# A change to a kernel

A Trainium2 kernel in Tile. Each change is traced through the code before it is run; then its result is given, and at the end why.

## The inputs

From the reference program:

~~~python
D_MODEL = 1024
BATCH = 1
SEQ = 256
DEPTH = 1
GRID_W = 64
CTX_LEN = 256
N_HEADS_M = 4
HEAD_DIM_M = 128
W_M = N_HEADS_M * HEAD_DIM_M
N_HEADS_H = 4
HEAD_DIM_H = 128
W_H = N_HEADS_H * HEAD_DIM_H
CONV_K = 3
CHUNK_M = 64
CHUNK_H = 32
N_EXPERTS = 32
TOP_K = 4
D_EXPERT = D_MODEL
SWIGLU_LIMIT = 7.0
SWIGLU_ALPHA = 1.702
MOE_BLOCK = 256
EPS = 1e-6
SPLIT_SIZES = (2 * W_M, W_M, W_M, W_H, W_H, W_H, 2 * W_H, D_MODEL, D_MODEL, 4 * N_HEADS_M)
SPLIT_POINTS = tuple(np.cumsum(SPLIT_SIZES)[:-1].tolist())
N_IN = int(sum(SPLIT_SIZES))
kernel_name = 'hybrid_mlstm_hgrn2_moe_dit'
_drawn_inputs = setup_inputs
def setup_inputs(seed: int = 0) -> dict:
    key = jax.random.key(seed)
    ks = jax.random.split(key, 32)
    nrm = jax.random.normal
    D, F, E, H = D_MODEL, D_EXPERT, N_EXPERTS, N_HEADS_M
    i_bias = 0.1 * nrm(ks[10], (DEPTH, 2, H))
    f_bias = 3.0 + 3.0 * jax.random.uniform(ks[11], (DEPTH, 2, H))
    b_in = jnp.concatenate([0.02 * nrm(ks[12], (DEPTH, N_IN - 4 * H)),
                            jnp.concatenate([i_bias, f_bias], axis=1).reshape(DEPTH, 4 * H)], axis=-1)
    return {
        'x': nrm(ks[0], (BATCH, SEQ, D)),
        'c': nrm(ks[1], (BATCH, D)),
        'ctx': nrm(ks[2], (BATCH, CTX_LEN, D)),
        'c_ctx': nrm(ks[3], (D,)),
        'w_ada': 0.5 * D ** -0.5 * nrm(ks[4], (DEPTH, D, 6 * D)),
        'b_ada': 0.02 * nrm(ks[5], (DEPTH, 6 * D)),
        'norm_mix_pre': 1.0 + 0.05 * nrm(ks[6], (DEPTH, D)),
        'norm_mix_post': 1.0 + 0.05 * nrm(ks[7], (DEPTH, D)),
        'norm_ffn_pre': 1.0 + 0.05 * nrm(ks[8], (DEPTH, D)),
        'norm_ffn_post': 1.0 + 0.05 * nrm(ks[9], (DEPTH, D)),
        'w_in': D ** -0.5 * nrm(ks[13], (DEPTH, D, N_IN)),
        'b_in': b_in,
        'conv_w': (CONV_K * CONV_K) ** -0.5 * nrm(ks[14], (DEPTH, CONV_K, CONV_K, 2 * W_M)),
        'lb_raw': 0.1 * nrm(ks[15], (DEPTH + 1, 2, W_H)),
        'm_norm': 1.0 + 0.05 * nrm(ks[16], (DEPTH, W_M)),
        'h_norm': 1.0 + 0.05 * nrm(ks[17], (DEPTH, W_H)),
        'w_pa': W_M ** -0.5 * nrm(ks[18], (DEPTH, W_M, D)),
        'w_pb': W_H ** -0.5 * nrm(ks[19], (DEPTH, W_H, D)),
        'w_out': D ** -0.5 * nrm(ks[20], (DEPTH, D, D)),
        'w_router': D ** -0.5 * nrm(ks[21], (DEPTH, D, E)),
        'b_router': 0.01 * nrm(ks[22], (DEPTH, E)),
        'w_gu': D ** -0.5 * nrm(ks[23], (DEPTH, E, D, 2 * F)),
        'b_gu': 0.02 * nrm(ks[24], (DEPTH, E, 2 * F)),
        'w_dn': F ** -0.5 * nrm(ks[25], (DEPTH, E, F, D)),
        'b_dn': 0.02 * nrm(ks[26], (DEPTH, E, D)),
    }
def setup_inputs(seed=0):
    import zlib
    import numpy as np
    out = dict(_drawn_inputs(seed))
    spreads = {}
    factors = {'norm_ffn_post': 3.786, 'lb_raw': 8.0, 'b_router': 4.083, 'b_gu': 8.0, 'b_dn': 8.0}
    for name, (base, spread) in spreads.items():
        noise = np.random.default_rng([zlib.crc32(name.encode()), seed]).standard_normal(out[name].shape)
        drawn = base * np.exp(spread * noise) if base else spread * noise
        out[name] = __import__('jax').numpy.asarray(drawn.astype(out[name].dtype))
    for name, factor in factors.items():
        out[name] = (out[name] * factor).astype(out[name].dtype)
    return out
~~~

## The kernel

This version passes the check below. Parts that the changes do not touch are left out, as marked.

~~~python
from contextlib import ExitStack
import concourse.bass as bass
import concourse.tile as tile
from concourse import mybir
from concourse._compat import with_exitstack
F32 = mybir.dt.float32
F32R = mybir.dt.float32r
BF = mybir.dt.bfloat16
I32 = mybir.dt.int32
U32 = mybir.dt.uint32
AF = mybir.ActivationFunctionType
OP = mybir.AluOpType
AX = mybir.AxisListType
PSUM = bass.MemoryType.PSUM
P = 128
D = 1024
KB = 8
T = 256
NTOK = 512
HM = 4
E = 32
CAP = 64
EPS = 1e-6
BIG = 30000.0
NEG = -1e30
LEVELS = (64, 32, 16, 8, 4, 2, 1)
NTERM = 11
MQ, MK, MV, MO = 0, 512, 1024, 1536
HQ, HI, HG, HF = 2048, 2560, 3072, 3584
GA, GB, MG = 4608, 5632, 6656
C_ID, C_TRI, C_IOT, C_ROW, C_CM = 0, 128, 256, 320, 352
C_LM = C_CM + 256
NCONST = C_LM + NTERM * 32
def _constants():
    import numpy as np
    c = np.zeros((P, NCONST), np.float32)
    p = np.arange(P)
    c[:, C_ID:C_ID + P] = np.eye(P)
    c[:, C_CM:C_CM + P] = np.where(p[:, None] <= p[None, :], 0.0, NEG)
    c[:, C_CM + P:C_CM + 2 * P] = np.where(p[:, None] >= p[None, :], 0.0, NEG)
    s = (p % 32)[:, None]
    t = np.arange(32)[None, :]
    term = 0
    for b in LEVELS[2:]:
        same = s // (2 * b) == t // (2 * b)
        c[:, C_LM + 32 * term:][:, :32] = same & (s % (2 * b) < b) & (t % (2 * b) >= b)
        c[:, C_LM + 32 * (term + 1):][:, :32] = same & (s % (2 * b) >= b) & (t % (2 * b) < b)
        term += 2
    c[:, C_LM + 32 * term:][:, :32] = s == t
    c[:, C_TRI:C_TRI + P] = p[:, None] < p[None, :]
    c[:, C_IOT:C_IOT + 64] = np.arange(64)[None, :]
    c[:, C_ROW:C_ROW + 32] = np.arange(32)[None, :]
    return c
@with_exitstack
def layer_kernel(ctx: ExitStack, tc, x, c, ctxt, c_ctx, w_ada, b_ada, n_mix_pre, n_mix_post, n_ffn_pre,
                 n_ffn_post, w_in, b_in, conv_w, lb_raw, m_norm, h_norm, w_pa, w_pb, w_out, w_router,
                 b_router, w_gu, b_gu, w_dn, b_dn, consts, out, dbg=None):
    nc = tc.nc
    x, ctxt, out = x[0], ctxt[0], out[0]
    w_ada, b_ada, w_in, b_in, conv_w = w_ada[0], b_ada[0], w_in[0], b_in[0], conv_w[0]
    w_pa, w_pb, w_out, w_router, b_router = w_pa[0], w_pb[0], w_out[0], w_router[0], b_router[0]
    w_gu, b_gu, w_dn, b_dn = w_gu[0], b_gu[0], w_dn[0], b_dn[0]
    def show(name, ap):
        if dbg is not None and name in dbg:
            nc.gpsimd.dma_start(dbg[name], ap)
    def pool(name, space=None, stack=ctx):
        kw = {} if space is None else {"space": space}
        return stack.enter_context(tc.tile_pool(name=name, bufs=1, reuse_waits="tile", **kw))
    def bcast_rows(vec, n):
        return bass.AP(tensor=vec.tensor, offset=vec.offset, ap=[[0, P], [1, n]])
    cp = pool("cp")
    keep = pool("keep")
    ident = cp.tile([P, P], F32, name="ident")
    tri = cp.tile([P, P], BF, name="tri")
    onb = cp.tile([P, P], BF, name="onb")
    idb = cp.tile([P, P], BF, name="idb")
    iot = cp.tile([P, CAP], F32, name="iot")
    ecol = cp.tile([P, E], F32, name="ecol")
    wr_sb = cp.tile([P, KB, E], F32, name="wr_sb")
    br_sb = cp.tile([P, E], F32, name="br_sb")
    eps = cp.tile([P, 1], F32, name="eps")
    yss = cp.tile([P, 16], F32, name="yss")
    nwt = cp.tile([P, 32], F32, name="nwt")
    nc.vector.memset(eps, EPS)
    nc.vector.memset(onb, 1.0)
    B_ADA, N_PRE, CV, CCTX, B_IN = 0, 48, 56, 64, 72
    CONV, LB, MN, HN = 0, 72, 88, 92
    g2n = keep.tile([P, D], F32, name="g2n")
    xr = keep.tile([P, 4 * D], F32, name="xr")
    x1, h2 = (xr[:, i * 2 * D:(i + 1) * 2 * D].rearrange("p (c d) -> p c d", c=2) for i in range(2))
    hmh = keep.tile([P, 4 * 512], F32, name="hmh")
    h_m, h_h = (hmh[:, i * D:(i + 1) * D].rearrange("p (c f) -> p c f", c=2) for i in range(2))
    xs = hmh.rearrange("p (k t) -> p k t", k=KB)
    pst = ExitStack()
    psm = pool("psm", PSUM, pst)
    front = ExitStack()
    fp = pool("fp", stack=front)
    qT = fp.tile([P, HM, T], F32, name="qT")
    kT = fp.tile([P, HM, NTOK], F32, name="kT")
    img = [fp.tile([P, 6, 66], F32, name=f"img{i}") for i in range(2)]
    cim = fp.tile([P, 258], F32, name="cim")
    xh = fp.tile([P, KB, NTOK], F32R, name="xh")
    xl = fp.tile([P, KB, NTOK], F32R, name="xl")
    msk = fp.tile([P, NCONST - C_CM], F32, name="msk")
    cmask = msk[:, 0:256].rearrange("p (d t) -> p d t", d=2)
    lmask = msk[:, 256:].rearrange("p (n t) -> p n t", t=32)
    cols = fp.tile([P, 124], F32, name="cols")
    cols2 = fp.tile([P, 96], F32, name="cols2")
    mgb = fp.tile([P, 2], F32, name="mgb")
    wmg = fp.tile([P, KB, 16], F32, name="wmg")
    bvi = fp.tile([P, 2, 512], F32, name="bvi")
    shc = fp.tile([P, 2, KB], F32, name="shc")
    scc = fp.tile([P, 2, KB], F32, name="scc")
    lb = fp.tile([P, 8], F32, name="lb")
    olb = fp.tile([P, 8], F32, name="olb")
    nb = fp.tile([P, 8], F32, name="nb")
    ss = fp.tile([P, 4], F32, name="ss")
    cs = fp.tile([P, KB, 32], F32, name="cs")
    csig = fp.tile([P, 16], F32, name="csig")
    ada_sb = fp.tile([P, 2, 512], F32, name="ada_sb")
    ringr, ringh, ringl = [front.enter_context(tc.tile_pool(name=n, bufs=b, side="right", reuse_waits="tile"))
                           for n, b in (("ringr", 2), ("ringh", 2), ("ringl", 2))]
    def raw_tile():
        return ringr.tile([P, 2048], F32, name="w", tag="w")
    st = ExitStack()
    sp = pool("sp", stack=st)
    rows = sp.tile([P, P], F32, name="rows")
    rows2 = sp.tile([P, P], F32, name="rows2")
    x_sb = x1
    mrow = sp.tile([P, 512], F32, name="mrow")
    ada_w = [sp.tile([P, 2048], F32, name=f"aw{k}") for k in range(KB)]
    nc.scalar.dma_start(ident, consts[:, C_ID:C_ID + P])
    nc.scalar.dma_start(rows[56:64], c[0].rearrange("(a b) -> a b", b=P))
    nc.scalar.dma_start(rows[64:72], c_ctx.rearrange("(a b) -> a b", b=P))
    nc.scalar.dma_start(rows[0:48], b_ada.rearrange("(a b) -> a b", b=P))
    nc.scalar.dma_start(rows[48:56], n_mix_pre[0].rearrange("(a b) -> a b", b=P))
    nc.scalar.dma_start(rows[72:124], b_in[0:6656].rearrange("(a b) -> a b", b=P))
    nc.sync.dma_start(x_sb, x.rearrange("(t p) d -> p t d", p=P))
    for k in range(KB):
        nc.sync.dma_start(ada_w[k], w_ada[k * P:(k + 1) * P, 0:2048])
    nc.scalar.dma_start(rows2[0:72], conv_w.rearrange("i j (a b) -> (i j a) b", b=P))
    nc.scalar.dma_start(rows2[72:88], lb_raw.rearrange("l d (a b) -> (l d a) b", b=P))
    nc.scalar.dma_start(rows2[88:92], m_norm[0].rearrange("(a b) -> a b", b=P))
    nc.scalar.dma_start(rows2[92:96], h_norm[0].rearrange("(a b) -> a b", b=P))
    for t_ in (mgb, ada_sb, cs):
        nc.vector.memset(t_, 0.0)
    for i in range(2):
        nc.gpsimd.memset(img[i], 0.0)
    nc.gpsimd.memset(cim, 0.0)
    def ada_load(c0, k):
        w = raw_tile()
        nc.sync.dma_start(w, w_ada[k * P:(k + 1) * P, c0:c0 + 2048])
        return w
    def ada_mm(bank, w, k):
        for j in range(4):
            nc.tensor.matmul(bank[32 * j:32 * j + 32, :], cs[:, k, :], w[:, 512 * j:512 * j + 512],
                             start=(k == 0), stop=(k == KB - 1), skip_group_check=True)
    def mm_bank():
        return psm.tile([P, 512], F32, name="mm", tag="mm", bufs=3)
    def half(w_, k0, nk, c0, n):
        def load():
            w = raw_tile()
            nc.sync.dma_start(w.rearrange("p (k f) -> p k f", f=n),
                              w_[k0 * P:(k0 + nk) * P, c0:c0 + n].rearrange("(k p) f -> p k f", p=P))
            return w
        return load
    def split(w, eng):
        hi = ringh.tile([P, 2048], F32R, name="wh", tag="wh")
        nc.scalar.copy(hi, w)
        lo = ringl.tile([P, 2048], F32R, name="wl", tag="wl")
        eng.tensor_tensor(lo, w, hi.bitcast(F32), op=OP.subtract)
        return hi, lo
    def mm3(o, l_, r_, start, stop):
        nc.tensor.matmul(o, l_[0], r_[0], start=start, stop=False)
        nc.tensor.matmul(o, l_[0], r_[1], start=False, stop=False)
        nc.tensor.matmul(o, l_[1], r_[0], start=False, stop=stop)
    tcol = psm.tile([P, 124], F32, name="tcol", tag="tr", bufs=1)
    nc.tensor.transpose(tcol, rows[0:124], ident[0:124, 0:124])
    nc.vector.tensor_copy(cols, tcol)
    nc.scalar.activation(csig, cols[:, CV:CV + 16], AF.Sigmoid)
    nc.vector.tensor_mul(cs[:, :, 0:2], cols[:, CV:CV + 16].rearrange("p (r k) -> p k r", k=KB),
                         csig.rearrange("p (r k) -> p k r", k=KB))
    tcol2 = psm.tile([P, 96], F32, name="tcol2", tag="O", bufs=1)
    nc.tensor.transpose(tcol2, rows2[0:96], ident[0:96, 0:96])
    nc.vector.tensor_copy(cols2, tcol2)
    nc.vector.tensor_sub(lb, cols2[:, LB:LB + 8], cols2[:, LB + 8:LB + 16])
    nc.scalar.activation(olb, lb, AF.Sigmoid, scale=-1.0)
    nc.scalar.activation(lb, lb, AF.Sigmoid)
    def rstd_of(dst, src, n):
        w = dst.shape[-1]
        a, t = nwt[:, 0:w], nwt[:, 16:16 + w]
        nc.vector.tensor_scalar(a, src, -0.5 / n, -0.5 * EPS, op0=OP.mult, op1=OP.add)
        nc.scalar.activation(dst, src, AF.Ln, bias=eps, scale=1.0 / n)
        nc.scalar.activation(dst, dst, AF.Exp, scale=-0.5)
        nc.vector.tensor_mul(t, dst, dst)
        nc.vector.tensor_mul(t, t, a)
        nc.vector.scalar_tensor_tensor(dst, t, 1.5, dst, op0=OP.add, op1=OP.mult)
    def tokens_T(toks, r, junk):
        sl = ss[:, 2 * r:2 * r + 2]
        for i in range(2):
            nc.scalar.activation(junk, toks[:, i], AF.Square, accum_out=sl[:, i:i + 1])
        rstd_of(sl, sl, D)
        for i in range(2):
            nc.vector.tensor_scalar(toks[:, i], toks[:, i], sl[:, i:i + 1], None, op0=OP.mult)
            for g in range(2):
                tp = psm.tile([P, 4, P], F32, name="tp", tag="A", bufs=2)
                for k in range(4):
                    nc.tensor.transpose(tp[:, k], toks[:, i, (4 * g + k) * P:(4 * g + k + 1) * P], ident)
                dst = xs[:, 4 * g:4 * g + 4, i * P:(i + 1) * P]
                if g == 0:
                    nc.vector.tensor_copy(dst, tp)
                else:
                    nc.scalar.copy(dst, tp)
    def modulate(r):
        for k in range(KB):
            sl = slice(r * T, (r + 1) * T)
            nc.vector.tensor_scalar(xh[:, k, sl], xs[:, k], scc[:, r, k:k + 1], shc[:, r, k:k + 1], op0=OP.mult,
                                    op1=OP.add)
            nc.scalar.activation(xs[:, k], xs[:, k], AF.Identity, scale=scc[:, r, k:k + 1], bias=shc[:, r, k:k + 1])
            nc.vector.tensor_sub(xl[:, k, sl], xs[:, k], xh[:, k, sl].bitcast(F32))
    tokens_T(x_sb, 0, h2[:, 0])
    bank = mm_bank()
    for k in range(KB):
        ada_mm(bank, ada_w[k], k)
    nc.vector.tensor_copy(mrow, bank)
    mt = psm.tile([P, 4, P], F32, name="mt", tag="tr", bufs=1)
    for s in range(4):
        nc.tensor.transpose(mt[:, s], mrow[:, s * P:(s + 1) * P], ident)
    mv_ = mt.rearrange("p s (j r) -> p j s r", r=32)
    sc4 = lambda a: a.rearrange("p (j s) -> p j s", s=4)
    for r in range(2):
        nc.vector.tensor_add(sc4(scc[:, r]), mv_[:, 2:4, :, r], sc4(cols[:, B_ADA + 8:B_ADA + 16]))
        nc.vector.scalar_tensor_tensor(scc[:, r], scc[:, r], 1.0, cols[:, N_PRE:N_PRE + 8], op0=OP.add, op1=OP.mult)
        nc.vector.tensor_add(sc4(shc[:, r]), mv_[:, 0:2, :, r], sc4(cols[:, B_ADA:B_ADA + 8]))
    modulate(0)
    bi = lambda col: cols[:, B_IN + col // P:B_IN + col // P + 1]
    work = []
    sig = []
    def after(instructions):
        stack = ExitStack()
        for i_ in instructions:
            stack.enter_context(tc.issue_after(i_.ins))
        return stack
    def exp_table(instructions):
        with after(instructions):
            ld = nc.scalar.preload_act_table_set("natural_log_exp_and_others")
        return after([ld])
    def step(n=1):
        for _ in range(n):
            while work:
                try:
                    next(work[0])
                    break
                except StopIteration:
                    work.pop(0)
    def blocks_T(n, *evac):
        def run(hi, lo):
            h3, l3 = (a.rearrange("p (k f) -> p k f", k=KB) for a in (hi, lo))
            for j, ev in enumerate(evac):
                def blk(j=j, ev=ev):
                    b = mm_bank()
                    cs_ = slice(j * P, (j + 1) * P)
                    for k in range(KB):
                        mm3(b[:, 0:n], (h3[:, k, cs_], l3[:, k, cs_]), (xh[:, k, 0:n], xl[:, k, 0:n]), k == 0,
                            k == KB - 1)
                    ev(b)
                yield blk
        return run
    def blocks_N(ev):
        def run(hi, lo):
            h3, l3 = (a.rearrange("p (k f) -> p k f", k=KB) for a in (hi, lo))
            for i in range(2):
                def blk(i=i):
                    b = mm_bank()
                    for c2 in range(2):
                        ts_ = slice((2 * i + c2) * P, (2 * i + c2 + 1) * P)
                        for k in range(KB):
                            mm3(b[:, c2 * 256:(c2 + 1) * 256], (xh[:, k, ts_], xl[:, k, ts_]), (h3[:, k], l3[:, k]),
                                k == 0, k == KB - 1)
                    ev(b, i)
                yield blk
        return run
    hg1 = ExitStack()
    hg2 = ExitStack()
    st.close()
    hp = pool("hp", stack=hg1)
    lf = hp.tile([P, 8, NTOK], F32, name="lf")
    kk = hp.tile([P, 8, NTOK], F32, name="kk")
    hq_ = hg2.enter_context(tc.tile_pool(name="hq_", bufs=1, side="right", reuse_waits="tile"))
    hqT = hq_.tile([P, HM, T], F32, name="hqT")
    hi_sb = hq_.tile([P, 4, 512], F32, name="hi_sb")
    scm = [hq_.tile([P, T], F32, name=f"scm{d}") for d in range(2)]
    cons1 = hq_.tile([P, T], F32, name="cons1")
    nc.gpsimd.memset(cons1, 1.0)
    nc.gpsimd.memset(scm[0], 1.0)
    nc.gpsimd.memset(scm[1], 1.0)
    nc.gpsimd.memset(scm[0][:, P:P + 1], 0.0)
    nc.gpsimd.memset(scm[1][:, P - 1:P], 0.0)
    pts = psm.tile([P, 4, P], F32, name="pts")
    nc.vector.memset(pts, 0.0)
    def ev_hq(j):
        def ev(b):
            sg = hq_.tile([P, T], F32, name="sg", tag="sg", bufs=2)
            sig.append(nc.scalar.activation(sg, b[:, 0:T], AF.Sigmoid, bias=bi(HQ + j * P)))
            nc.vector.scalar_tensor_tensor(hqT[:, j], b[:, 0:T], bi(HQ + j * P), sg, op0=OP.add, op1=OP.mult)
        return ev
    def ev_hf(r):
        def ev(b):
            sig.append(nc.scalar.activation(lf[:, r], b, AF.Sigmoid, bias=bi(HF + r * P)))
            sig.append(nc.scalar.activation(kk[:, r], b, AF.Sigmoid, bias=nb[:, r:r + 1], scale=-1.0))
        return ev
    def ev_hi(cc):
        def ev(b, i):
            nc.vector.tensor_add(hi_sb[:, 2 * i:2 * i + 2, cc * 256:(cc + 1) * 256], b.rearrange("p (c f) -> p c f", c=2),
                                 bvi[:, 1:2, cc * 256:(cc + 1) * 256].to_broadcast([P, 2, 256]))
        return ev
    def log_f(r):
        nc.scalar.activation(lf[:, r], lf[:, r], AF.Ln, scale=olb[:, r:r + 1], bias=lb[:, r:r + 1])
        nc.vector.tensor_scalar(kk[:, r], kk[:, r], olb[:, r:r + 1], None, op0=OP.mult)
    def hgrn_head(h):
        q = hqT[:, h]
        rl = (h, 4 + h)
        A = hq_.tile([P, 2, T], F32, name="A", tag="A_", bufs=1)
        nc.vector.tensor_tensor_scan(A[:, 0], scm[0], lf[:, rl[0], 0:T], 0.0, OP.mult, OP.add)
        nc.vector.tensor_tensor_scan(A[:, 1, ::-1], scm[1][:, ::-1], lf[:, rl[1], 0:T][:, ::-1], 0.0, OP.mult, OP.add)
        G = hq_.tile([P, 2, T], F32, name="G", tag="G_", bufs=1)
        nc.gpsimd.memset(G[:, 0, T - 1:T], 0.0)
        nc.gpsimd.memset(G[:, 1, 0:1], 0.0)
        one = cons1[:, 0:T - 1]
        nc.vector.tensor_tensor_scan(G[:, 0, 0:T - 1][:, ::-1], one, lf[:, rl[0], T + 1:NTOK][:, ::-1], 0.0, OP.mult, OP.add)
        nc.vector.tensor_tensor_scan(G[:, 1, 1:T], one, lf[:, rl[1], T:NTOK - 1], 0.0, OP.mult, OP.add)
        nc.scalar.activation(G, G, AF.Exp)
        for d in range(2):
            nc.gpsimd.tensor_tensor(G[:, d], G[:, d], kk[:, rl[d], T:NTOK], op=OP.mult)
        X = xr[:, 0:14 * T].rearrange("p (d l t) -> p d l t", d=2, t=T)
        Y = hq_.tile([P, 2, 4, P], F32, name="Y", tag="Y", bufs=1)
        q2 = q.rearrange("p (c t) -> p c t", c=2)
        ks = hq_.tile([P, T], F32, name="ks", tag="ks", bufs=1)
        nc.gpsimd.tensor_tensor(ks, kk[:, rl[0], 0:T], kk[:, rl[1], 0:T], op=OP.add)
        yield
        for d in range(2):
            qh, kh = (1, 0) if d == 0 else (0, 1)
            for li, B in enumerate(LEVELS):
                a4 = A[:, d].rearrange("p (n u b) -> p n u b", u=2, b=B)
                x4 = X[:, d, li].rearrange("p (n u b) -> p n u b", u=2, b=B)
                n = T // (2 * B)
                ref = a4[:, :, 0, B - 1:B] if d == 0 else a4[:, :, 1, 0:1]
                ref = ref.to_broadcast([P, n, B])
                nc.vector.tensor_sub(x4[:, :, qh], a4[:, :, qh], ref)
                nc.vector.tensor_sub(x4[:, :, kh], ref, a4[:, :, kh])
            nc.scalar.activation(X[:, d], X[:, d], AF.Exp)
            first, last = (0, 1) if d == 0 else (1, 0)
            kc = kk[:, rl[d], 0:T]
            end = A[:, d, P - 1:P] if d == 0 else A[:, d, P:P + 1]
            nc.scalar.activation(Y[:, d, 0:2], A[:, d].rearrange("p (c t) -> p c t", c=2), AF.Exp)
            nc.scalar.activation(Y[:, d, 2], A[:, d, last * P:(last + 1) * P], AF.Exp, bias=end)
            nc.scalar.activation(Y[:, d, 3], A[:, d, first * P:(first + 1) * P], AF.Exp, scale=-1.0, bias=end)
            nc.gpsimd.tensor_tensor(Y[:, d, 0:2], Y[:, d, 0:2], q2, op=OP.mult)
            nc.gpsimd.tensor_tensor(Y[:, d, 2], Y[:, d, 2], q2[:, last], op=OP.mult)
            nc.gpsimd.tensor_tensor(Y[:, d, 3], Y[:, d, 3], kc[:, first * P:(first + 1) * P], op=OP.mult)
            yield
        for d in range(2):
            qh, kh = (1, 0) if d == 0 else (0, 1)
            kc = kk[:, rl[d], 0:T]
            for li, B in enumerate(LEVELS):
                x4 = X[:, d, li].rearrange("p (n u b) -> p n u b", u=2, b=B)
                q4 = q.rearrange("p (n u b) -> p n u b", u=2, b=B)
                k4 = kc.rearrange("p (n u b) -> p n u b", u=2, b=B)
                eng = nc.gpsimd if d == 1 and li >= 3 else nc.vector
                eng.tensor_tensor(x4[:, :, qh], x4[:, :, qh], q4[:, :, qh], op=OP.mult)
                eng.tensor_tensor(x4[:, :, kh], x4[:, :, kh], k4[:, :, kh], op=OP.mult)
        tr = psm.tile([P, 2, 2, P], F32, name="trh", tag="tr", bufs=1)
        for d in range(2):
            for ch in range(2):
                nc.tensor.transpose(tr[:, d, ch], G[:, d, ch * P:(ch + 1) * P], ident)
        kt = hq_.tile([P, 2, 2, P], F32, name="kt", tag="kt", bufs=1)
        nc.scalar.activation(kt, tr, AF.Identity)
        hs = slice(h * P, (h + 1) * P)
        yield
        so = psm.tile([P, 2, P], F32, name="so", tag="O", bufs=1)
        for d in range(2):
            for ch in range(2):
                nc.tensor.matmul(so[:, d], kt[:, d, ch], hi_sb[:, 2 + ch, hs], start=(ch == 0), stop=(ch == 1))
        s0 = hq_.tile([P, 2, P], F32, name="s0", tag="s0", bufs=1)
        nc.scalar.activation(s0, so, AF.Identity)
        nc.tensor.matmul(pts[:, 1], Y[:, 0, 3], Y[:, 0, 1], start=True, stop=True)
        nc.tensor.matmul(pts[:, 2], Y[:, 1, 3], Y[:, 1, 0], start=True, stop=True)
        for ch in range(2):
            blk = pts[:, 3 * ch]
            xl_ = lambda d, li, a, n: X[:, d, li, ch * P + a:ch * P + a + n]
            nc.tensor.matmul(blk[0:64, 64:128], xl_(0, 0, 0, 64), xl_(0, 0, 64, 64), start=True, stop=True)
# ... lines 392 to 398 left out
        pt = hq_.tile([P, 4, P], F32, name="pt", tag="pt", bufs=1)
        nc.scalar.activation(pt, pts, AF.Identity)
        for ch in range(2):
            db = psm.tile([P, NTERM, 32], F32, name="db", tag="A", bufs=2)
# ... lines 403 to 410 left out
            dm = hq_.tile([P, NTERM, 32], F32, name="dm", tag="dm", bufs=1)
            nc.vector.tensor_mul(dm, db, lmask)
            ds_ = hq_.tile([P, 32], F32, name="ds_", tag="ds_", bufs=2)
# ... lines 414 to 418 left out
        for ch in range(2):
            o = psm.tile([P, P], F32, name="ho_", tag="O", bufs=1)
# ... lines 421 to 450 left out
    M = {}
    def mlstm_pool():
        hg1.close()
        M["stack"] = ExitStack()
        mp = M["mp"] = pool("mp", stack=M["stack"])
        M["v"] = mp.tile([P, 4, HM, P + 1], F32, name="v_sb")
        nc.gpsimd.memset(M["v"][:, :, :, P:P + 1], 1.0)
        M["one"] = mp.tile([R36, NTOK], F32, name="cone")
        nc.gpsimd.memset(M["one"], 1.0)
        for n in ("gi", "gf", "ga", "gb"):
            M[n] = mp.tile([R36, NTOK], F32, name=n + "_")
        M["gcol"] = mp.tile([P, 8, R36], F32, name="gcol")
    def gates():
# ... lines 464 to 467 left out
        wz = mp.tile([P, KB, P], F32R, name="wz", tag="wt0")
        wzl = mp.tile([P, KB, P], F32R, name="wzl", tag="wt1")
# ... lines 470 to 498 left out
        tg = psm.tile([P, 8, R36], F32, name="tg", tag="tr", bufs=1)
        for i, src in enumerate((gi, gb_)):
            for ch in range(4):
                nc.tensor.transpose(tg[:, 4 * i + ch], src[:, ch * P:(ch + 1) * P], ident[0:R36, 0:R36])
        nc.scalar.activation(gcol[:, 0:4], tg[:, 0:4], AF.Identity)
        nc.scalar.activation(gcol[:, 4:8], tg[:, 4:8], AF.Exp)
    def silu_qk():
        sg = hq_.tile([P, 2, NTOK], F32, name="csg", tag="Y")
        n_ = 0
        for h in range(HM):
            for a, n, sc in ((qT[:, h], T, float(P) ** -0.5), (kT[:, h], NTOK, None)):
                g = sg[:, n_ % 2, 0:n]
                n_ += 1
                sig.append(nc.scalar.activation(g, a, AF.Sigmoid))
                if sc is None:
                    nc.vector.tensor_mul(a, a, g)
                else:
                    nc.vector.scalar_tensor_tensor(a, a, sc, g, op0=OP.mult, op1=OP.mult)
    def ev_v(cc):
        def ev(b, i):
            bv = bvi[:, 0:1, cc * 256:(cc + 1) * 256].rearrange("p o (h d) -> p o h d", d=P)
            for c2 in range(2):
                nc.vector.tensor_add(M["v"][:, 2 * i + c2, 2 * cc:2 * cc + 2, 0:P],
                                     b[:, c2 * 256:(c2 + 1) * 256].rearrange("p (h d) -> p h d", d=P), bv[:, 0])
        return ev
    def g_col(d, kind, is_ctx, ch, h):
        if d == 0:
            i = ch if is_ctx else 2 + ch
        else:
            i = 2 + ch if is_ctx else ch
        return M["gcol"][:, 4 * kind + i, 32 * d + h:32 * d + h + 1]
    def mlstm_head(h):
        mp, ga_, v_sb = M["mp"], M["ga"], M["v"]
        sA = psm.tile([P, 2, T], F32, name="sA", tag="A", bufs=2)
        sB = psm.tile([P, 2, T], F32, name="sB", tag="A", bufs=2)
# ... lines 534 to 537 left out
        mb = psm.tile([P, 2, T], F32, name="mb", tag="tr", bufs=1)
# ... lines 539 to 542 left out
        nm = mp.tile([P, 2, T], F32, name="nm", tag="nm", bufs=1)
        nc.scalar.activation(nm, mb, AF.Identity)
        nx = mp.tile([P, 2, 3, P], F32, name="nx", tag="nx", bufs=1)
# ... lines 546 to 550 left out
        W = []
        for d in range(2):
            wt = mp.tile([P, 7, P], F32, name="wt", tag=f"wt{d}", bufs=1)
# ... lines 554 to 556 left out
            lo, hi = ((4, 6), (6, 7)) if d == 0 else ((4, 5), (5, 7))
            for ch, (a, z) in enumerate((lo, hi)):
                exps.append(nc.scalar.activation(wt[:, a:z], nx[:, d, a - 4:z - 4], AF.Exp, bias=g_col(d, 0, False, ch, h)))
            nc.vector.tensor_mul(wt[:, 0:4], wt[:, 0:4], sA.rearrange("p a (c t) -> p (a c) t", c=2))
# ... lines 561 to 569 left out
        for tch in range(2):
            o = psm.tile([P, 2, P + 1], F32, name="mo_", tag="O", bufs=1)
            for d in range(2):
# ... lines 573 to 576 left out
                else:
                    terms += [(4, 0), (5, 1)] if tch == 0 else [(6, 1)]
                for n, (blk, vch) in enumerate(terms):
                    nc.tensor.matmul(o[:, d], wt[:, blk], v_sb[:, vch, h], start=(n == 0), stop=(n == len(terms) - 1))
            den = mp.tile([P, 2], F32, name="den", tag="den", bufs=2)
            dn2 = mp.tile([P, 2], F32, name="dn2", tag="dn2", bufs=2)
# ... lines 583 to 592 left out
    L = {}
    def late_pool():
        hg2.close()
        L["stack"] = ExitStack()
        lp = L["pool"] = L["stack"].enter_context(tc.tile_pool(name="late", bufs=1, side="right", reuse_waits="tile"))
        L["moh"] = lp.tile([P, 2, HM, T], F32, name="gmoh")
        L["mo"], L["hg"] = L["moh"][:, 0], L["moh"][:, 1]
        L["ga"], L["gb"] = (xr[:, i * 2 * D:(i + 1) * 2 * D].rearrange("p (k t) -> p k t", t=T) for i in range(2))
        L["aT"] = lp.tile([P, 2, 2, HM, T], F32R, name="aT")
        for n in ("g1n", "a2"):
            L[n] = lp.tile([P, D], F32, name=n)
        L["s2"] = ada_sb.rearrange("p a b -> p (a b)")
    def ada_rest():
        for i in range(8):
            nc.gpsimd.dma_start(ada_sb[32 * (i % 4):32 * (i % 4) + 1, i // 4, :],
                                b_ada[2048 + 512 * i:2560 + 512 * i].rearrange("(a b) -> a b", a=1))
        for hf in range(2):
            b = mm_bank()
            for k in range(KB):
                ada_mm(b, ada_load(2048 + 2048 * hf, k), k)
                if k % 4 == 3:
                    step()
            nc.vector.tensor_add(ada_sb[:, hf], ada_sb[:, hf], b)
    def ada_rows():
# ... lines 617 to 619 left out
        for i, (n, vec) in enumerate((("g1n", n_mix_post[0]), ("s2", None), ("a2", n_ffn_pre[0]), ("g2n", n_ffn_post[0]))):
            dst = g2n if n == "g2n" else L[n]
            nc.sync.dma_start(dst, bass.AP(tensor=dr.tensor, offset=dr.offset + 1024 * i, ap=[[0, P], [1, D]]))
            if vec is not None:
                nrm = M["mp"].tile([P, D], F32, name="nrm", tag="wt1")
# ... lines 625 to 629 left out
    def ev_gate(n, c0, blk):
        def ev(b):
            nc.scalar.activation(L[n][:, blk], b[:, 0:T], AF.Identity, bias=bi(c0 + blk * P))
        return ev
    units = []
    def unit(load, run, before=None, after_=None):
        units.append((load, run, before, after_))
    def win(c0):
        return half(w_in, 0, KB, c0, 256)
    def ctx_tokens():
        tokens_T(ctmp[:, 0:2], 1, ctmp[:, 2])
        modulate(1)
# ... lines 642 to 650 left out
    def to_hgrn():
        silu_qk()
        estack.append(exp_table(sig))
        for r in (0, 4, 1, 5, 2, 6, 3, 7):
            log_f(r)
        work.extend(hgrn_head(h) for h in range(HM))
    for cc in range(2):
        unit(win(HI + 256 * cc), blocks_N(ev_hi(cc)), None if cc else to_hgrn, ada_rest if cc else None)
    def to_mlstm():
        step(100)
        mlstm_pool()
        work.append(gates())
        step(2)
    for cc in range(2):
        unit(win(MV + 256 * cc), blocks_N(ev_v(cc)), None if cc else to_mlstm)
    def to_late():
        step(100)
        work.extend(mlstm_head(h) for h in range(HM))
        late_pool()
        ada_rows()
# ... lines 671 to 678 left out
    def prep(u):
        n_split[0] += 1
        w = u[0]()
        return split(w, nc.gpsimd if n_split[0] % 3 == 0 else nc.vector)
# ... lines 683 to 685 left out
    def small_loads():
# ... lines 687 to 689 left out
        nc.sync.dma_start(wmg, w_in[:, MG:MG + 16].rearrange("(k p) f -> p k f", p=P))
        for g, (col, pp) in enumerate(((0, 0), (0, 32), (1, 0), (1, 32))):
            nc.sync.dma_start(mgb[pp:pp + 4, col:col + 1],
                              b_in[MG + 4 * g:MG + 4 * g + 4].rearrange("(a b) -> a b", b=1))
        tmp = hq_.tile([P, 352], F32, name="tmp", tag="Y")
# ... lines 695 to 700 left out
        nc.sync.dma_start(br_sb, bcast_rows(b_router, E))
    for i, u in enumerate(units):
        if u[2]:
            u[2]()
# ... lines 705 to 724 left out
    hj = M["mp"].tile([P, 4 * P], F32, name="hj", tag="nm")
# ... lines 726 to 731 left out
    rstd_of(hss, hss, P)
    estack.pop().close()
    sg2 = []
    with after(exps[-8:]):
# ... lines 736 to 744 left out
    for i, (src, gate, nrm) in enumerate(((h_m, gmo, MN), (h_h, ghg, HN))):
        for h in range(HM):
            tr = psm.tile([P, 2, P], F32, name="tra", tag="A", bufs=2)
# ... lines 748 to 757 left out
    for q_ in range(2):
        (ah, al), (bh, bl) = [[a.rearrange("p (k f) -> p k f", k=HM) for a in m] for m in mcur]
        for j in range(4):
            blk = 4 * q_ + j
            cs_ = slice(j * P, (j + 1) * P)
            b = mm_bank()
            for i, (h_, l_) in enumerate(((ah, al), (bh, bl))):
                for k in range(HM):
                    mm3(b[:, i * T:(i + 1) * T], (h_[:, k, cs_], l_[:, k, cs_]), (aT[i][0][:, k], aT[i][1][:, k]),
# ... lines 767 to 775 left out
    for q_ in range(4):
        w = merges[4 + q_]()
        if q_ < 2:
            hl_ = [r_.tile([P, 2048], F32R, name="wo", tag=t_) for r_, t_ in ((ringh, "wh"), (ringl, "wl"))]
# ... lines 780 to 787 left out
    ys2 = M["mp"].tile([P, 2, 2], F32, name="ys2")
    yj = M["mp"].tile([P, 512], F32, name="yj", tag="gf")
# ... lines 790 to 815 left out
    scr = rt.tile([P, 4 * 512], F32, name="scr")
    h2T = scr.rearrange("p (k t) -> p k t", k=KB)
    hb = [rt.tile([P, 2, D], BF, name=f"hb{i}") for i in range(3)]
    bgu = rt.tile([P, 512], F32, name="bgu")
    lg = rt.tile([P, 2, E], F32, name="lg")
    top = rt.tile([P, 2, 8], F32, name="top")
    idx = rt.tile([P, 2, 8], U32, name="idx")
    idf = rt.tile([P, 2, 8], F32, name="idf")
    tw = rt.tile([P, 2, 4], F32, name="tw")
    tsm = rt.tile([P, 2], F32, name="tsm")
    eq = rt.tile([P, 2, 4, E], F32, name="eq")
    wsel = rt.tile([P, 2, E], F32, name="wsel")
    big = rt.tile([P, 2, E], F32, name="big")
    mbf = rt.tile([P, 2, E], BF, name="mbf")
    R = rt.tile([P, 2, E], F32, name="R")
    cnt = rt.tile([P, E], I32, name="cnt")
    cmax = rt.tile([P, 1], I32, name="cmax")
# ... lines 833 to 835 left out
    lp = psm.tile([P, 2, E], F32, name="lp", tag="O", bufs=1)
    for ch in range(2):
        sl = slice(ch * P, (ch + 1) * P)
        for g in range(2):
            tr = psm.tile([P, 4, P], F32, name="trr", tag="A", bufs=2)
# ... lines 841 to 860 left out
    rk = psm.tile([P, 3, E], F32, name="rk", tag="tr", bufs=1)
# ... lines 862 to 874 left out
    for ch in range(2):
        nc.scalar.activation(tw[:, ch], top[:, ch, 0:4], AF.Exp, bias=tsm[:, ch:ch + 1])
    estack.pop().close()
    nc.vector.tensor_reduce(tsm, tw, AX.X, OP.add)
    nc.vector.reciprocal(tsm, tsm)
# ... lines 880 to 883 left out
    wtp = psm.tile([E, T], F32, name="wtp", tag="mm", bufs=3)
# ... lines 885 to 894 left out
    NR = 9
    order = list(range(NR))
    n_chunk = [0]
    def chunk():
        n_chunk[0] += 1
        i = order[(n_chunk[0] - 1) % len(order)]
        return wring.tile([P, 4096], F32, name="wc", tag=f"c{i}")
    def sum_bias():
        bdn = scr[0:E, D:2 * D]
        nc.gpsimd.dma_start(bdn, b_dn)
        for ch in range(2):
            for hf in range(2):
                b = pm.tile([P, 512], F32, name="b", tag="sc", bufs=2)
                nc.tensor.matmul(b, wT[:, ch * P:(ch + 1) * P], bdn[:, hf * 512:hf * 512 + 512], start=True, stop=True)
                nc.scalar.activation(acc[:, ch, hf * 512:hf * 512 + 512], b, AF.Identity)
# ... lines 910 to 923 left out
    def gather(e, n=CAP):
        G = P // n
        oh = mo.tile([P, 2, n], BF, name="oh", tag=f"oh{n}", bufs=2 if n == CAP else 1)
        for ch in range(2):
            nc.vector.tensor_scalar(oh[:, ch], iot[:, 0:n], R[:, ch, e:e + 1], None, op0=OP.is_equal)
        xp = pm.tile([P, KB, n], F32, name="xp", tag="xp")
# ... lines 930 to 937 left out
        else:
            xg = mo.tile([P, KB, CAP], F32, name="xg", tag="xg", bufs=2)
        nc.scalar.activation(xg, xp, AF.Identity)
        op_ = pm.tile([P, T], BF, name="op_", tag="ot")
# ... lines 942 to 944 left out
        ohT = mo.tile([P, T], F32, name="ohT", tag=f"ohT{n}", bufs=2 if n == CAP else 1)
        nc.vector.tensor_copy(ohT, op_)
        return xg, ohT
    def gate_up(e, gu, xg, n=CAP, between=()):
        G = P // n
        W = D // G
        banks = [pm.tile([P, 512], F32, name=t, tag=t)[:, 0:W] for t in ("pg", "pu")]
# ... lines 952 to 971 left out
    def act_T(u, n=CAP):
        G = P // n
        J = KB // G
        tp = pm.tile([P, J, G, n], F32, name="tpa", tag="tpa")
        for j in range(J):
            nc.tensor.transpose(tp[:, j].rearrange("p g c -> p (g c)"), u[:, j * P:(j + 1) * P], ident)
        aT_ = hm4[2 if n == CAP else 3][:, 0:J * P].rearrange("p (j g c) -> p j g c", j=J, g=G)
        nc.scalar.activation(aT_, tp, AF.Identity)
        return aT_
    def down_mm(dn, aT_, hf, n=CAP):
        G = P // n
        J = KB // G
        b = pm.tile([P, 512], F32, name="dn", tag="dn")
        for j in range(J):
            for g in range(G):
                i = J * g + j
                nc.tensor.matmul(b[n * g:n * g + n, :], aT_[:, j, g], dn[i // 4][:, i % 4, hf * 512:hf * 512 + 512],
                                 start=(j == 0), stop=(j == J - 1), skip_group_check=True)
        nc.scalar.activation(hm4[hf], b, AF.Identity)
    def scatter(e, ohT, hf):
        for ch in range(2):
            s = pm.tile([P, 512], F32, name="sc", tag="sc", bufs=2)
            nc.tensor.matmul(s, ohT[:, ch * P:(ch + 1) * P], hm4[hf], start=True, stop=True)
            dst = acc[:, ch, hf * 512:hf * 512 + 512]
            nc.vector.scalar_tensor_tensor(dst, s, wsel[:, ch, e:e + 1], dst, op0=OP.mult, op1=OP.add)
    def more_slots(e, gu, dn, first):
        nc.vector.tensor_scalar(R[:, :, e], R[:, :, e], -float(first), None, op0=OP.add)
        xg, ohT = gather(e, 32)
        aT_ = act_T(gate_up(e, gu, xg, 32), 32)
        for hf in range(2):
            down_mm(dn, aT_, hf, 32)
            scatter(e, ohT, hf)
    def down_last(e, dn, aT_, ohT):
        b = pm.tile([P, 512], F32, name="dn", tag="dn")
# ... lines 1006 to 1012 left out
        for ch in range(2):
            for hf in range(2):
                ps_ = slice(64 * hf, 64 * hf + 64)
                s = pm.tile([P, 512], F32, name="sc", tag="sc", bufs=2)
# ... lines 1017 to 1020 left out
    def count(src):
        return nc.values_load(src, min_val=0, max_val=T)
    nxt = gather(0)
    prev = None
    for e in range(E):
# ... lines 1026 to 1043 left out
        prev = (e, dn, aT_, ohT)
    order = [i for n, i in enumerate(order) if n not in ((6 * E - 1) % NR, (6 * E - 2) % NR)]
    with tc.If(count(cmax[0:1, 0:1]) > 2 * CAP):
        for e in range(E):
# ... lines 1048 to 1053 left out
    for ch in range(2):
# ... lines 1055 to 1061 left out
        nc.sync.dma_start(out[ch * P:(ch + 1) * P], x1[:, ch])
    estack.pop().close()
    moe.close()
_INS = ["x", "c", "ctx", "c_ctx", "w_ada", "b_ada", "norm_mix_pre", "norm_mix_post", "norm_ffn_pre", "norm_ffn_post",
        "w_in", "b_in", "conv_w", "lb_raw", "m_norm", "h_norm", "w_pa", "w_pb", "w_out", "w_router", "b_router",
        "w_gu", "b_gu", "w_dn", "b_dn"]
_OUTS = [((1, 256, 1024), "float32")]
def kernel(**inputs):
# ... lines 1070 to 1076 left out
    for name in _INS + ["consts"]:
        a = _constants() if name == "consts" else _np.ascontiguousarray(inputs[name])
        arrays[f"in_{name}_dram"] = a
        args.append(nc.dram_tensor(f"in_{name}_dram", a.shape, _mybir.dt.from_np(a.dtype), kind="ExternalInput").ap())
    for i, (shape, dtype) in enumerate(_OUTS):
        dt = _mybir.dt.from_np(_np.dtype(dtype))
        args.append(nc.dram_tensor(f"out_{i}_dram", shape, dt, kind="ExternalOutput").ap())
# ... lines 1084 to 1088 left out
~~~

## The check

Each version is built for the chip and then run in the instruction-level simulator with its race detector on. The run must end, and the outputs must be finite and agree with the reference within bounds. A version can fail by a data race, a semaphore race, a deadlock, NaN or inf, wrong values, a read of memory that it has not written, or a refusal by the build. The simulator fills memory that was never written with NaN and refuses most reads of bytes that still belong to an earlier tile. Tile gives a tile its slot at its first write; tiles of one tag take their slots in the order in which the code first writes them, while other ready work may be reordered; a deadlock over slots is found when the kernel is built. The race detector takes semaphore waits and drains, with what follows from them, as order. Queue order serves between TensorE's matmuls and transposes, except in the row-tile case below; on another engine it does not order a compute instruction's write after an earlier compute instruction's read, whatever the distance. It also counts as data races, when nothing orders them, two engines on one PSUM bank and 32-partition quadrant, reads included; two matmuls from different row tiles of one tiling mode into one bank and quadrant; and two Pool instructions in which different Q7 cores both read or both write the same 16 partitions, the cores being counted from each operand's start partition. A wait on an engine's compute instruction covers its earlier compute instructions. Most reads of SBUF or PSUM bytes last written under another tensor's name are refused, padding included.

## Change 1, to the kernel above

~~~diff
--- before.py
+++ after.py
@@ -80,7 +80,7 @@
     br_sb = cp.tile([P, E], F32, name="br_sb")
     eps = cp.tile([P, 1], F32, name="eps")
     yss = cp.tile([P, 16], F32, name="yss")
-    nwt = cp.tile([P, 32], F32, name="nwt")
+    nwt = [cp.tile([P, w], F32, name=f"nwt{i}") for i, w in enumerate((1,) * 12 + (16,) * 2 + (2,) * 4)]
     nc.vector.memset(eps, EPS)
     nc.vector.memset(onb, 1.0)
     B_ADA, N_PRE, CV, CCTX, B_IN = 0, 48, 56, 64, 72
@@ -188,7 +188,7 @@
     nc.scalar.activation(lb, lb, AF.Sigmoid)
     def rstd_of(dst, src, n):
         w = dst.shape[-1]
-        a, t = nwt[:, 0:w], nwt[:, 16:16 + w]
+        a, t = (nwt.pop()[:, 0:w] for _ in range(2))
         nc.vector.tensor_scalar(a, src, -0.5 / n, -0.5 * EPS, op0=OP.mult, op1=OP.add)
         nc.scalar.activation(dst, src, AF.Ln, bias=eps, scale=1.0 / n)
         nc.scalar.activation(dst, dst, AF.Exp, scale=-0.5)
~~~

### Trace

1. Hunks in order.
 - Hunk 1: the single `nwt = cp.tile([P, 32], F32, name="nwt")` becomes a list of 18 `cp` tiles, `nwt0` to `nwt17`: twelve of width 1, two of width 16, four of width 2.
 - Hunk 2: in `rstd_of`, `a` and `t` are no longer the column ranges 0:w and 16:16+w of one tile. They are two tiles popped from the end of the list. No PSUM bank, semaphore or loop index is touched.

2. Does the Python construct work? `a, t = (nwt.pop()[:, 0:w] for _ in range(2))` unpacks exactly two items. Both `w` and `nwt` are closure names, and `nwt` is only mutated, never rebound, so no unbound local arises. The `w` in the list comprehension stays local to it. The `[:, 0:w]` slice is taken on each popped tile.

3. Pops by call. The list ends in `nwt14` to `nwt17`, width 2.
 - Call 1, `tokens_T(x_sb, 0, ...)`: `sl = ss[:, 0:2]`, w = 2, a = `nwt17`, t = `nwt16`.
 - Call 2, `tokens_T(ctmp[:, 0:2], 1, ...)`: w = 2, a = `nwt15`, t = `nwt14`.
 - Call 3, `rstd_of(hss, hss, P)`: a = `nwt13`, t = `nwt12`, width 16. The line that makes `hss` is left out. Two mixers, four heads and two token chunks give 16, and the old layout allowed at most 16 columns before `a` met `t`.
 - Later calls: twelve width-1 tiles serve six calls. Three token norms (mix post, ffn pre, ffn post) over two chunks would use exactly six, but those calls stand in left-out lines, so their number and widths are not confirmed here.

4. Could `ctx_tokens` be traced after the `hss` call, which would hand a width-2 call a 16-wide tile? It belongs to the front half, since `modulate(1)` fills the `xh` columns that the projections read. The `hss` call follows the unit loop. Even in the reverse order the `ss` calls would fit, and the visible order agrees with the widths.

5. Do 18 names in one `bufs=1` pool share a slot? Each has its own name `nwt{i}`, just as `img{i}` and `aw{k}` have. `ada_w` holds eight tiles under that scheme, and each name has its own slot. No slot is reused, hence there is no release to wait for and no cycle.

6. Who writes the bytes before they are read? `tensor_scalar(a, src, ...)` writes all w columns of `a`. `tensor_mul(t, dst, dst)` writes all w columns of `t`. Then `tensor_mul(t, t, a)` and the closing `scalar_tensor_tensor` read them under the same tile names. Columns beyond w are never read. All operands are fp32 in SBUF starting at partition 0, so the quadrants agree.

7. Ordering: `src` and `dst` are the same in the printed calls. `a` is computed from `src` on Vector before the Scalar `Ln` overwrites it. That write-after-read is on `sl` or `hss`, not on the changed tiles, and Tile tracks it from the accesses. The old scratch also tied one call's writes to the previous call's reads; with separate tiles that hazard no longer exists, so nothing is left unordered.

8. Space, with tiles padded to 32 bytes per partition. The front phase, with `sp` open, is close to the limit.
 - `cp` before: 512+256+256+256+256+128+1024+128+32+64+128 = 3040. The new tiles take 16×32 + 2×64 = 640 in place of 128, giving 3552.
 - `keep`: 4096+16384+8192 = 28672.
 - `fp`: 12288 (qT, kT) + 3200 (img) + 1056 + 32768 + 2432 + 512 + 384 + 32 + 512 + 4096 + 128 + 96 + 32 + 1024 + 64 + 4096 = 62720.
 - Rings: 6×8192 = 49152. `sp`: 512+512+2048+65536 = 68608.
 - Sum: 212704, before 212192. The Trainium skill's SBUF page gives 224 KiB less 16 KiB of descriptor scratch, about 208 KiB. It fits with about 100 bytes over.

9. Other phases. `hp` plus the printed `hq_` tiles come to about 66176, below `sp`. `mp` plus `hq_` come to 68576, also below. The expert phase, with nine 16384-byte chunks, is also full, but its pools are partly left out (`gather`, `gate_up`, lines 790 to 815), so no total can be formed; the growth is 512 bytes.

10. Weighing. No race, unwritten read or arithmetic change appears; the formula keeps its values. The residual risks are a refusal, from the unseen expert-phase total or from a pop count above 18. The riskiest new access is the read of `a` in `tensor_mul(t, t, a)`, closed by `nc.vector.tensor_scalar(a, src, ...)` writing the same w columns. The forecast is a pass.

Verdict before the run: it passes the check (chance of passing: 82 in 100).

### Result

The version passed the check.

## Why change 1 passed

A near version deadlocked:

~~~text
DeadlockException: Deadlock detected!
Tile nwt_87 (needed by I-186, InstTensorTensor from kernel.py::195) is waiting for a slot of tag 'nwt' (without tag= or offset=, a tile's tag is its name) of pool 'cp' (bufs=1); all of that tag's slots are held by nwt_88.
Tile G_1609 (needed by I-1610, InstMemset from kernel.py::327) is waiting for a slot of tag 'G_' of pool 'hq_' (bufs=1); all of that tag's slots are held by G_1164.
Tile wh_377 (needed by I-378, InstTensorCopy from kernel.py::169) is waiting for a slot of tag 'wh' (without tag= or offset=, a tile's tag is its name) of pool 'ringh' (bufs=2); all of that tag's slots are held by wh_308, wh_315.
[cut]
~~~

From that version to this one:

~~~diff
--- before.py
+++ after.py
@@ -81,5 +81,5 @@
     eps = cp.tile([P, 1], F32, name="eps")
     yss = cp.tile([P, 16], F32, name="yss")
-    nwt = [cp.tile([P, w], F32, name="nwt") for w in (1,) * 12 + (16,) * 2 + (2,) * 4]
+    nwt = [cp.tile([P, w], F32, name=f"nwt{i}") for i, w in enumerate((1,) * 12 + (16,) * 2 + (2,) * 4)]
     nc.vector.memset(eps, EPS)
     nc.vector.memset(onb, 1.0)
~~~

The risk is two scratch tiles alive at once. In `rstd_of`, `tensor_scalar(a, src, ...)` writes `a`, then `tensor_mul(t, dst, dst)` makes the first write to `t`, and `tensor_mul(t, t, a)` still reads `a`. So `t` needs its slot before `a` can be released.

The near version named all 18 tiles `nwt`. Its message states the rule: without `tag=` or `offset=` a tile's tag is its name, and `cp` has `bufs=1`, so one slot served all 18. The message gives `nwt_87`, needed by the tensor-tensor instruction I-186, waiting on the slot held by `nwt_88`. The ids fit the first call, likely: the last tile in the list is popped as `a`, the one before it as `t`. The release of `a` waits for a multiply that itself waits for `t`. The G_ and wh waits in the message are likely knock-on stalls.

`name=f"nwt{i}"` gives each tile its own tag and slot, so no release is needed. Before the change, `a` and `t` were column ranges of one tile, which held a single slot. The deadlock is found while building, so no program reaches a chip. Space holds too: the front phase comes to 212704 of about 212,800 bytes per partition.

The trace in hindsight. The forecast was right. Step 5 decided it, by giving each `nwt{i}` its own slot; step 6 supplies the overlap of `a` and `t` that makes this necessary, though the trace did not join the two. The byte counts of step 8 recompute to 3040, 3552, 62720 and 212704, and the 66176 and 68576 of step 9 also hold. Steps 3, 4, 9 and 10 leaned on left-out lines: the making of `hss`, the later `rstd_of` calls and the expert-phase total. The pass settles that the list is never exhausted, that each popped tile is wide enough and that the 512 added bytes fit; it does not show that exactly 18 pops occur.

To carry over. When one scratch tile is split into several in a `bufs=1` pool, check the names: tiles that share a name and are given no `tag=`, `offset=` or `bufs=` of their own share a tag and its one slot, so two that must be live together deadlock at build.
